# A change to a kernel

A Trainium2 kernel in Tile. Each change is traced through the code before it is run; then its result is given, and at the end why.

## The inputs

From the reference program:

~~~python
D_MODEL = 1024
BATCH = 1
SEQ = 1024
DEPTH = 1
EPS = 1e-6
A_HEAD_DIM = 64
A_HEADS_PER_GROUP = 4
A_GROUPS = ((128, 1), (512, 4), (2048, 16))
A_HEADS = A_HEADS_PER_GROUP * len(A_GROUPS)
A_WIDTH = A_HEADS * A_HEAD_DIM
A_OUT = A_HEADS_PER_GROUP * A_HEAD_DIM
A_ROT_DIM = A_HEAD_DIM // 4
A_ROPE_THETA = 500000.0
B_HEADS = 8
B_NOPE = 64
B_ROPE = 32
B_QK = B_NOPE + B_ROPE
B_V = 64
B_Q_RANK = 512
B_KV_RANK = 256
B_ROPE_THETA = 10000.0
B_BLOCK = 128
B_OUT = B_HEADS * B_V
D_FF = 4 * D_MODEL
IN_A = 3 * A_WIDTH
IN_B = B_Q_RANK + B_KV_RANK + B_ROPE
IN_G = 2 * D_MODEL
IN_TOTAL = IN_A + IN_B + IN_G
kernel_name = "hybrid_dilated_swa_mla_block"
_drawn_inputs = setup_inputs
def setup_inputs(seed: int = 0) -> dict:
    key = jax.random.key(seed)
    ks = jax.random.split(key, 18)
    f = jnp.float32
    def w(k, shape):
        return jax.random.normal(k, shape, f) * (shape[0] ** -0.5)
    def gain(k, n):
        return 1.0 + 0.05 * jax.random.normal(k, (n,), f)
    return {
        "x": jax.random.normal(ks[0], (BATCH, SEQ, D_MODEL), f),
        "norm_mix_pre": gain(ks[1], D_MODEL),
        "w_in": w(ks[2], (D_MODEL, IN_TOTAL)),
        "b_gate": 0.02 * jax.random.normal(ks[3], (IN_G,), f),
        "mla_q_norm": gain(ks[4], B_Q_RANK),
        "mla_w_uq": w(ks[5], (B_Q_RANK, B_HEADS * B_QK)),
        "mla_kv_norm": gain(ks[6], B_KV_RANK),
        "mla_w_ukv": w(ks[7], (B_KV_RANK, B_HEADS * (B_NOPE + B_V))),
        "w_o_a": w(ks[8], (A_OUT, D_MODEL)),
        "w_o_b": w(ks[9], (B_OUT, D_MODEL)),
        "w_out": w(ks[10], (D_MODEL, D_MODEL)),
        "norm_mix_post": gain(ks[11], D_MODEL),
        "norm_mlp_pre": gain(ks[12], D_MODEL),
        "w_ff1": w(ks[13], (D_MODEL, D_FF)),
        "w_ff2": w(ks[14], (D_FF, D_MODEL)),
        "norm_mlp_post": gain(ks[15], D_MODEL),
    }
def setup_inputs(seed=0):
    import zlib
    import numpy as np
    out = dict(_drawn_inputs(seed))
    spreads = {}
    factors = {'b_gate': 8.0}
    for name, (base, spread) in spreads.items():
        noise = np.random.default_rng([zlib.crc32(name.encode()), seed]).standard_normal(out[name].shape)
        drawn = base * np.exp(spread * noise) if base else spread * noise
        out[name] = __import__('jax').numpy.asarray(drawn.astype(out[name].dtype))
    for name, factor in factors.items():
        out[name] = (out[name] * factor).astype(out[name].dtype)
    return out
~~~

## The kernel

This version passes the check below. Parts that the changes do not touch are left out, as marked.

~~~python
from contextlib import ExitStack
import numpy as np
import concourse.bass as bass
import concourse.tile as tile
from concourse import mybir
from concourse.masks import make_identity
from concourse._compat import with_exitstack
F32 = mybir.dt.float32
F32R = mybir.dt.float32r
AF = mybir.ActivationFunctionType
ALU = mybir.AluOpType
AX = mybir.AxisListType
P = 128
S = 1024
D = 1024
KT = D // P
TT = S // P
EPS = 1e-6
BIG = 3.0e38
NEG = -1.0e30
HA = 64
NJ = 4
NQK = 384
QR, KVR, ROPE = 512, 256, 32
BH, BQK, BV = 8, 96, 64
A_SCALE = HA ** -0.5
B_SCALE = BQK ** -0.5
DFF = 4096
def f32(ap):
    return ap.bitcast(F32)
class Filler:
    def __init__(self, gen):
        self.gen, self.credit = gen, 0.0
    def run(self, ns):
        self.credit += ns
        while self.credit > 0 and self.gen is not None:
            try:
                self.credit -= next(self.gen)
            except StopIteration:
                self.gen = None
    def upto(self, there):
        while self.gen is not None and not there():
            try:
                next(self.gen)
            except StopIteration:
                self.gen = None
        self.credit = 0.0
@with_exitstack
def tile_hybrid_block(ctx: ExitStack, tc: tile.TileContext, a: dict):
    nc = tc.nc
    V, C, G, PE, SP = nc.vector, nc.scalar, nc.gpsimd, nc.tensor, nc.sync
    def pool(stack, name, side="left", **kw):
        return stack.enter_context(tc.tile_pool(name=name, bufs=1, side=side, reuse_waits="tile", **kw))
    def psum_pool(stack, name):
        return stack.enter_context(tc.tile_pool(name=name, bufs=1, space=bass.MemoryType.PSUM, reuse_waits="tile"))
    ctx.enter_context(tc.manual_schedule())
    const = pool(ctx, "const")
    dram = ctx.enter_context(tc.tile_pool(name="dram", bufs=1, space=bass.MemoryType.DRAM))
    zg = [dram.tile([P, S], F32, name=f"zg{i}") for i in range(2 * KT)]
    hd = [dram.tile([P, D], F32, name=f"hd{i}") for i in range(TT)]
    ud = [dram.tile([P, S], F32, name=f"ud{i}") for i in range(DFF // P)]
    st_ps = ExitStack()
    ps = [psum_pool(st_ps, "psP")]
    def wide(name, tag="w", bufs=1):
        return ps[0].tile([P, 1024], F32, tag=tag, name=name, bufs=bufs)
    nbank = {}
    def bank(name, tag="n", bufs=None):
        return ps[0].tile([P, 512], F32, tag=tag, name=name, bufs=bufs or nbank[tag])
    def split(hi, lo, src, sub=None):
        C.copy(hi, src)
        (sub or V).tensor_sub(lo, src, f32(hi))
    def mm3(out, lhs, rhs, first, last):
        (lh, ll), (rh, rl) = lhs, rhs
        PE.matmul(out, lh, rh, start=first, stop=False)
        PE.matmul(out, lh, rl, start=False, stop=False)
        PE.matmul(out, ll, rh, start=False, stop=last)
    class Seven:
        def __init__(self, fetch, b, first, rest, parts, tmp, work, nz=4):
            self.load, self.b, self.first, self.rest, self.parts = fetch, b, first, rest, parts
            self.tmp, self.work, self.nz = tmp, work, nz
            self.raw, self.ops, self.s1 = {}, {}, {}
        def fetch(self, u, *es):
            for e in es:
                self.raw[u, e] = self.load(u, e)
        def blocks(self, u):
            return [self.raw[u, e][:, c:c + 512] for e in range(2) for c in (0, 512)]
        def take(self, u, name, src):
            self.ops[name, u] = self.parts(src)
        def first_parts(self, u):
            self.take(u, "a11", self.raw[u, 0][:, :512])
            self.take(u, "a12", self.raw[u, 0][:, 512:])
        def times(self, out, u, name, b, first, last):
            wh, wl = self.ops.pop((name, u))
            for k in range(4):
                c = slice(k * P, (k + 1) * P)
                bh, bl = self.b[b](k)
                PE.matmul(out, wh[:, c], bh, start=first and k == 0, stop=False, skip_group_check=True)
                PE.matmul(out, wh[:, c], bl, start=False, stop=False, skip_group_check=True)
                PE.matmul(out, wl[:, c], bh, start=False, stop=k == 3, skip_group_check=True)
        def p1(self, u):
            z = bank("ps_z1", "n", self.nz)
            self.times(z, u, "a11", "b11", True, True)
            self.s1[u] = [z]
        def keep1(self, u):
            self.s1[u].append(self.work())
            C.copy(self.s1[u][1], self.s1[u][0])
        def p2(self, u):
            self.times(self.s1[u][0], u, "a12", "b21", False, True)
        def sums(self, u, new=None):
            a11, _, a21, a22 = self.blocks(u)
            new = new or self.tmp
            s1, s2 = new(), new()
            V.tensor_add(s1, a21, a22)
            V.tensor_sub(s2, s1, a11)
            return s1, s2
        def sum_parts(self, u, s1, s2):
            self.take(u, "s2", s2)
            self.take(u, "s1", s1)
        def all_parts(self, u, x):
            if x:
                self.take(u, "a11", self.raw[u, 0][:, :512])
            s1, s2 = self.sums(u)
            yield
            self.sum_parts(u, s1, s2)
            yield
            if x:
                self.take(u, "a12", self.raw[u, 0][:, 512:])
            yield from self.late_parts(u, s2)
        def late_parts(self, u, s2):
            a11, a12, a21, a22 = self.blocks(u)
            s3, s4 = self.tmp(), self.tmp()
            V.tensor_sub(s3, a11, a21)
            V.tensor_sub(s4, a12, s2)
            yield
            self.take(u, "s3", s3)
            self.take(u, "s4", s4)
            yield
            self.take(u, "a22", a22)
            yield
# ... lines 140 to 168 left out
    HD = KT // 2
    gpre = const.tile([P, KT], F32, name="gpre")
    SP.dma_start(gpre, a["g_pre"])
    ident = const.tile([P, P], F32, name="ident")
    make_identity(nc, ident)
    mhalf = const.tile([P, TT], F32, name="mhalf")
    G.memset(mhalf, -0.5)
    ones = const.tile([P, 1], F32, name="ones")
    G.memset(ones, 1.0)
    bgate = const.tile([P, 2 * KT], F32, name="bgate")
    glat = const.tile([P, 6], F32, name="glat")
    r = const.tile([P, TT], F32, name="r")
    rkv = const.tile([P, TT], F32, name="rkv")
    rq = const.tile([P, TT], F32, name="rq")
    r1 = const.tile([P, TT], F32, name="r1")
    r2 = const.tile([P, TT], F32, name="r2")
    kpe = const.tile([P, TT, ROPE], F32, name="kpe")
    def rsqrt(out, v):
        G.tensor_tensor(out, v, mhalf[:, :v.shape[1]], op=ALU.pow)
    vd = dram.tile([S, 6 * 192], F32, name="vd")
    rx = [dram.tile([192, S], F32, name=f"rx{i}") for i in range(2)]
    nx = dram.tile([1152, S], F32, name="nx")
    lat = [dram.tile([P, S], F32, name=f"lat{i}") for i in range(6)]
    st_oA, st_oB = ExitStack(), ExitStack()
    oA_pool = pool(st_oA, "oA", "right")
    oA = oA_pool.tile([P, 2, S], F32, name="oA")
    oA4 = [oA[:, i, c:c + 512] for i in range(2) for c in (0, 512)]
    st_x = ExitStack()
    X = {}
    def open_x(*names):
        for n in names:
            px_ = pool(st_x, f"x_{n}", "right")
            X[n] = [px_.tile([P, HD, 512], F32R, name=f"x_{n}{c}") for c in "hl"]
    open_x("b21", "b22", "t1", "b11")
    QUARTER = {(0, 0): "b11", (0, 1): "t1", (1, 0): "b21", (1, 1): "b22"}
# ... lines 204 to 206 left out
    pwk = pool(st_p, "pwk")
    pop = pool(st_p, "pop")
    st_0 = ExitStack()
    p0 = pool(st_0, "p0", "right")
    xrow = [p0.tile([P, D], F32, name=f"xrow{t}") for t in range(TT)]
    rbc = p0.tile([P, 2, 512], F32, name="rbc")
    vos = oA.rearrange("p k t -> p (k t)")
    G.memset(vos[:, :1728], 1.0)
    def fetch_p(src):
        raw = praw.tile([P, 1024], F32, tag="raw", name="raw_p", bufs=4)[:, :src.shape[-1]]
        SP.dma_start(raw, src)
        return raw
    def op_p(src, sub=G):
        n = src.shape[-1]
        hi, lo = [pop.tile([P, 512], F32R, tag="op", name="op_p", bufs=17)[:, :n] for _ in range(2)]
        split(hi, lo, src, sub)
        return hi, lo
    def work_p():
        return oA4.pop() if last_unit else pwk.tile([P, 512], F32, tag="wk", name="wk", bufs=16)
    def tmp_p():
        return ptS.tile([P, 512], F32, tag="tS", name="tS_p", bufs=8)
    halves = [slice(0, 512), slice(512, S)]
    NV = (384, 416)
    xraw, wv = [], {}
    last_unit = []
    def fetch_v(i, m):
        n = 2 * NV[i]
        wv[i, m] = fetch_p(a[f"w_v{i + 1}"][:, m * n:(m + 1) * n])
    def parts_v(i, m):
        n = NV[i]
        raw = wv.pop((i, m))
        return [op_p(raw[:, c:c + n]) for c in (0, n)]
    row = lambda t: SP.dma_start(xrow[t], a["x"][t * P:(t + 1) * P, :])
    for k in range(KT):
        xraw.append([work_p() for _ in halves])
# ... lines 242 to 252 left out
    ss = const.tile([P, TT], F32, name="ss")
    def square(t):
        if t % 2:
            C.activation(xrow[t], xrow[t], AF.Square, accum_out=ss[:, t:t + 1])
        else:
            V.tensor_tensor_reduce(out=xrow[t], in0=xrow[t], in1=xrow[t], scale=1.0, scalar=0.0,
                                   op0=ALU.mult, op1=ALU.add, accum_out=ss[:, t:t + 1])
    w1, w2 = [], []
    for k in range(KT):
        i, kk = divmod(k, HD)
        for j in range(2):
            hi, lo = X[QUARTER[i, j]]
            C.activation(hi[:, kk], xraw[k][j], AF.Copy, scale=gpre[:, k:k + 1])
            V.scalar_tensor_tensor(lo[:, kk], xraw[k][j], gpre[:, k:k + 1], f32(hi[:, kk]),
                                   op0=ALU.mult, op1=ALU.subtract)
            if k % 2 == 0 and j == 0:
                w1 += parts_v(0, k // 2)
        if k > 1:
# ... lines 271 to 275 left out
    def project(tiles, out, w, n):
        for k in range(KT):
            for t in tiles:
                hi, lo = X[QUARTER[k // HD, t // HD]]
                c = slice(t % HD * P, t % HD * P + P)
                mm3(out[t][:, :n], (hi[:, k % HD, c], lo[:, k % HD, c]), w[k], k == 0, k == KT - 1)
    def store_v(t, pp, i, scale):
        vo = vos[:, t % 3 * 576:t % 3 * 576 + 576]
        v4 = vo.rearrange("p (c u d) -> p c u d", c=3, u=3)
        C.activation(v4[:, :, 0:3:2, :], pp[:, :384].rearrange("p (c e d) -> p c e d", c=3, e=2), AF.Copy, scale=scale)
        SP.dma_start(vd[t * P:(t + 1) * P, i * 576:i * 576 + 576], vo)
# ... lines 287 to 314 left out
    def store_2(t, scale):
        store_v(t, out2[t], 1, scale)
        C.activation(kpe[:, t, :], out2[t][:, 384:416], AF.Copy, scale=scale)
    NU = 17
# ... lines 319 to 353 left out
    def put(u, e, j, z):
        tok = halves[j]
        if u < 2:
            done[e, j] = z
            if (1 - e, j) in done:
                z1, z2 = done.pop((0, j)), done.pop((1, j))
                o = [tmp_p() for _ in range(4)]
                cos, sin = tabs[0][j], tabs[1][j]
# ... lines 362 to 372 left out
        if u < 6:
            n = (2 * (u - 2) + e) * P
            SP.dma_start(nx[n:n + P, tok], z)
        elif u < 9:
            i = min(u - 6, 1)
            if u < 8 and e == j:
                C.activation(sums[i][j], z, AF.Square)
            else:
# ... lines 381 to 391 left out
    def put_first(u, z):
        o = work_p()
        C.copy(o, z)
        put(u, 0, 0, o)
    proj.work, proj.first, proj.rest = work_p, put_first, put
    def mean_square(i, rank, out):
        pp = bank("ps_st", "n", 2)
        for t in range(TT):
            PE.matmul(pp[:, t:t + 1], sums[i][t // 4][:, t % 4 * P:t % 4 * P + P], ones, start=True, stop=True)
        V.tensor_scalar(out, pp[:, :TT], 1.0 / rank, EPS, op0=ALU.mult, op1=ALU.add)
        rsqrt(out, out)
# ... lines 403 to 441 left out
    def fetch(src, rp=pw, bufs=4):
        raw = rp.tile([P, 1024], F32, tag="raw", name="raw", bufs=bufs)
        m = src.shape[-1]
        SP.dma_start(raw[:, :m], src)
        return raw[:, :m]
    def parts(raw, tag="W", size=768, bufs=8, sub=G):
        m = raw.shape[-1]
        hi = pw.tile([P, size], F32R, tag=tag, name=f"{tag}h", bufs=bufs)
        lo = pw.tile([P, size], F32R, tag=tag, name=f"{tag}l", bufs=bufs)
        split(hi[:, :m], lo[:, :m], raw, sub)
        return hi, lo
    def parts_g(raw, sub=G):
        return parts(raw, "wg", 1024, 4, sub)
    def tokens(ap, g, b):
        if g == 0:
            return ap[:, b * P:(b + 1) * P]
        d = 4 if g == 1 else 8
        v = ap.rearrange("p (i d) -> p d i", d=d)
        if g == 1:
            return v[:, b // 2, (b % 2) * P:(b % 2 + 1) * P]
        return v[:, b, :]
    QT, KTt, vt = {}, {}, {}
    def load_qk(j, g):
        for s_, (d, tag) in enumerate(((QT, "Q"), (KTt, "K"))):
            t_ = pqk.tile([HA + 1, S], F32, tag=tag, name=tag, bufs=5)
            d[j, g] = t_
            u = 6 * j + 3 * s_ + g
            for i in range(2):
                SP.dma_start(t_[8 * i:8 * i + 8], rx[i][8 * u:8 * u + 8])
            SP.dma_start(t_[16:HA], nx[48 * u:48 * u + 48])
        chores.append(lambda: G.memset(KTt[j, g][HA:HA + 1], -1.0))
    def load_v(g, pr):
        t_ = pa.tile([P, TT, 192], F32, tag="v", name="v", bufs=3)
        vt[g, pr] = t_
        c = (2 * g + pr) * 192
        src = vd[:, c:c + 192]
        if g == 0:
            SP.dma_start(t_, src.rearrange("(b p) c -> p b c", p=P))
        elif g == 1:
            src = src.rearrange("(h p d) c -> p d h c", h=2, d=4)
            for d in range(4):
                SP.dma_start(t_[:, 2 * d:2 * d + 2], src[:, d])
        else:
            SP.dma_start(t_, src.rearrange("(p b) c -> p b c", b=TT))
    chores = []
    load_qk(0, 0)
    q_raw = {}
    Qtok = pb.tile([P, TT, BH * BQK], F32, name="Qtok")
    def fetch_q(i):
        o = (3072, 4096, 3072, 4608)[i]
        q_raw[i] = Qtok.rearrange("p t c -> p (t c)")[:, o:o + 1024].rearrange("p (k t) -> p k t", k=4)
        for k in range(4):
            SP.dma_start(q_raw[i][:, k], lat[2 + k][:, i * 256:(i + 1) * 256])
    def parts_q(i):
        qp = [pw.tile([P, 1024], F32R, tag="wg", name="qp", bufs=4).rearrange("p (k t) -> p k t", k=4) for _ in range(2)]
        split(*qp, q_raw.pop(i), G if i else V)
        return qp
    w_uq = [fetch(a["w_uq"][:, k * 768:k * 768 + 768]) for k in range(4)]
    fetch_q(0)
    madd, m01, padd, p01 = [pmask.tile([P, n], F32, name=f"mask{i}") for i, n in enumerate((256, 512, P, P))]
    cb = p1.tile([P, TT, 32], F32, name="cb")
    sb = p1.tile([P, TT, 32], F32, name="sb")
# ... lines 504 to 506 left out
    SP.dma_start(cb, a["cos_b"])
    SP.dma_start(sb, a["sin_b"])
    load_qk(0, 2)
    for t_, n in ((padd, "par_add"), (m01, "band_01"), (p01, "par_01")):
        SP.dma_start(t_, a[n])
    wuq = [parts(x, sub=V if i == 3 else G) for i, x in enumerate(w_uq)]
    while chores:
        chores.pop(0)()
    chores += [lambda: load_v(0, 0), lambda: load_v(1, 0), lambda: load_v(2, 0), lambda: load_qk(1, 0), lambda: load_qk(1, 1)]
    chores += [lambda x=x: SP.dma_start(*x) for x in leave]
    def band(b, n):
        return (64 if b == 0 else 0), (192 if b == n - 1 else 256)
    def other(ap, g, b):
        n = TT if g == 0 else 2
        bb = b if g == 0 else b % 2
        lo, hi = band(bb, n)
        t0 = bb * P - 64 + lo
        if g == 0:
            return ap[:, t0:t0 + hi - lo]
        return ap.rearrange("p (i d) -> p d i", d=4)[:, b // 2, t0:t0 + hi - lo]
    def rounded(j, g):
        qh = pr_.tile([HA, S], F32R, tag="qh", name="qh", bufs=2)
        kh = pr_.tile([HA, S], F32R, tag="kh", name="kh", bufs=2)
        (V.tensor_copy if j or g else C.copy)(qh, QT[j, g][0:HA])
        C.copy(kh, KTt[j, g][0:HA])
        return qh, kh
    mgs = {}
    def maxima(j, g, b0, qh, kh):
# ... lines 535 to 546 left out
        for b, dst, mask, m in todo:
            junk = pa.tile([P, 256], F32, tag="junk", name="junk", bufs=1)
            V.tensor_tensor_reduce(out=junk[:, :m], in0=dst, in1=mask, scale=1.0, scalar=-BIG,
                                   op0=ALU.add, op1=ALU.max, accum_out=mgs[j][:, g, b:b + 1])
    def shift_a(j, g):
        row = QT[j, 0][HA:HA + 1]
        for hf in range(2):
            pm = bank("ps_mT")
            for b in range(4):
                PE.transpose(pm[0:HA + 1, b * P:(b + 1) * P],
                             mgs[j][:, g, hf * 4 + b:hf * 4 + b + 1].to_broadcast([P, HA + 1]), ident)
            src = pm[HA:HA + 1, :]
            if g == 0:
                C.copy(row[:, hf * 512:hf * 512 + 512], src)
            else:
                d = 4 if g == 1 else 8
                mine = row.rearrange("p (i d) -> p i d", d=d)[:, :, hf * d // 2:(hf + 1) * d // 2]
                V.tensor_max(mine, src.rearrange("p (d i) -> p i d", d=d // 2), mine)
    def shifts(j):
        mgs[j] = pa.tile([P, 3, TT], F32, tag="mg", name="mg", bufs=2)
        for g in range(3):
            for n, b in enumerate(range(0, TT, 2 if g < 2 else 4)):
                if n == 0:
                    now = near.pop()
                maxima(j, g, b, *now)
                if b + 4 == TT and g < 2:
                    near.append(rounded(j, g + 1))
                if g and n == 1:
                    shift_a(j, g - 1)
                yield 420 if j else 800
        yield 800
        shift_a(j, 2)
        if j + 1 < NJ:
            near.append(rounded(j + 1, 0))
        yield 2500
        C.copy(QT[j, 1][HA:HA + 1], QT[j, 0][HA:HA + 1])
        V.tensor_copy(QT[j, 2][HA:HA + 1], QT[j, 0][HA:HA + 1])
    def attend_a(j):
        pr, e = divmod(j, 2)
        po = wide("ps_oA")
        seen = set()
        def pv(g, b, rhs, out, bk):
            PE.matmul(out, vt[g, pr][:, b, e * 64:e * 64 + P], rhs, start=bk not in seen, stop=False, skip_group_check=True)
            seen.add(bk)
        def scores(g, b0):
            pq = bank("ps_sA")
            pt = pa.tile([P, 512], F32, tag="pA", name="pA", bufs=4)
            q, k = QT[j, g], KTt[j, g]
            if g < 2:
                n = TT if g == 0 else 2
# ... lines 597 to 638 left out
        for g, b0 in [(g, b) for g in range(2) for b in range(0, TT, 2)] + [(2, 0), (2, 4)]:
            late.append((g, b0, scores(g, b0)))
            yield 420
            if len(late) > 2:
                values(*late.pop(0))
        for l in late:
            yield 420
            values(*l)
        mine, its = (slice(0, 64), slice(64, 128)) if e == 0 else (slice(64, 128), slice(0, 64))
        C.copy(oA[mine, pr], po[mine])
        if e == 0:
            Lp[0] = pw.tile([P, 1024], F32, tag="raw", name="Lp", bufs=4)
        V.tensor_copy(Lp[0][mine], po[its])
        if e == 1:
            L = Lp[0]
            def norm(c):
                n = slice(c, c + P)
                V.reciprocal(L[:, n], L[:, n])
                G.tensor_mul(oA[:, pr, n], oA[:, pr, n], L[:, n])
            chores.extend(lambda c=c: norm(c) for c in range(0, S, P))
    Lp = [None]
    kvh = pkv.tile([P, 2, S], F32R, name="kvh")
    kvl = pkv.tile([P, 2, S], F32R, name="kvl")
    def rope_b(v, c, s, n):
        t1 = p1.tile([P, n, 32], F32, tag="rb", name="rb1", bufs=2)
        t2 = p1.tile([P, n, 32], F32, tag="rc", name="rb2", bufs=1)
        G.tensor_mul(t1, v, c)
        G.tensor_mul(t2[:, :, 0:16], v[:, :, 16:32], s[:, :, 0:16])
        G.tensor_mul(t2[:, :, 16:32], v[:, :, 0:16], s[:, :, 16:32])
        G.tensor_add(v, t1, t2)
    NB = 5
    ready = []
    def query_steps():
# ... lines 672 to 688 left out
        for t in range(TT):
            i = t // 2
            if t % 2 == 0 and i + 1 < 4:
                qps.append(parts_q(i + 1))
            if t % 2 == 0 and i + 2 < 4:
                fetch_q(i + 2)
            if t == 5:
                wu.append(fetch(a["w_uk"]))
            if t == 6:
                wu.append(fetch(a["w_uv"]))
                wu[0] = parts_g(wu[0])
            for c in range(2 if t < 6 else 1):
                yield from four(t, c)
# ... lines 702 to 710 left out
        queries_b(0, 0)
        yield 430
        yield from four(7, 1)
        queries_b(0, 1)
        yield 430
        ready.append(True)
        yield 0
        wu[1] = parts_g(wu[1], V)
        yield 1300
        for b in range(NB):
            values_b(0, b, "n")
            yield 420
    ups = Filler(query_steps())
    def latents_kv():
        raws = [fetch(lat[i]) for i in range(2)]
        def times_r(j):
            pr = bank("ps_r")
            for t in range(4):
                PE.transpose(pr[:, t * P:(t + 1) * P], rkv[:, 4 * j + t:4 * j + t + 1].to_broadcast([P, P]), ident)
            for i in range(2):
                V.tensor_mul(raws[i][:, halves[j]], raws[i][:, halves[j]], pr)
        chores.extend(lambda j=j: times_r(j) for j in range(2))
        chores.extend(lambda i=i: split(kvh[:, i], kvl[:, i], raws[i], G) for i in range(2))
    NR = BQK + 1
    stK = ExitStack()
    KTh, KTl, QTh, QTl, mxp = [], [], [], [], []
    toks = halves
    wu = []
    pk_ = pool(stK, "pk")
    def open_b():
        mxp.append(pk_)
        for n, d, q in (("KTh", KTh, 2), ("KTl", KTl, 2), ("QTh", QTh, 1), ("QTl", QTl, 1)):
            d += [pk_.tile([NR, S], F32R, name=f"{n}{i}") for i in range(q)]
        for i in range(2):
            G.memset(f32(KTh[i][96:97]), -1.0)
            G.memset(f32(KTl[i][96:97]), 0.0)
        G.memset(f32(QTl[0][96:97]), 0.0)
    def third_b():
        pk_ = pool(stK, "pk3")
        for n, d in (("QTh", QTh), ("QTl", QTl)):
            d.append(pk_.tile([NR, S], F32R, name=f"{n}1"))
        G.memset(f32(QTl[1][96:97]), 0.0)
        for n, d, x in (("KTh", KTh, -1.0), ("KTl", KTl, 0.0)):
            d.append(pk_.tile([NR, S], F32R, name=f"{n}2"))
            G.memset(f32(d[2][96:97]), x)
    vB, vpool = {}, []
    def keys_b(pr, hf, tag="d"):
        tok = slice(hf * 512, hf * 512 + 512)
        pp = bank("ps_kB", tag)
        for k in range(2):
            o = slice(k * 512 + pr * P, k * 512 + pr * P + P)
            mm3(pp, (wu[0][0][:, o], wu[0][1][:, o]), (kvh[:, k, tok], kvl[:, k, tok]), k == 0, k == 1)
        def take(e):
            i = (2 * pr + e) % 3
            split(KTh[i][0:64, tok], KTl[i][0:64, tok], pp[e * 64:e * 64 + 64])
        return take
    def queries_b(h, hf):
        e = h % 2
        tok = slice(hf * 512, hf * 512 + 512)
        pq = bank("ps_qB", "d")
        for t in range(4):
            PE.transpose(pq[0:BQK, t * P:(t + 1) * P], Qtok[:, hf * 4 + t, h * BQK:(h + 1) * BQK], ident)
        split(QTh[e][0:BQK, tok], QTl[e][0:BQK, tok], pq[0:BQK])
    mx = {}
    def max_b(h, t):
        if t == 0:
            mx[h] = mxp[0].tile([P, 2, TT], F32, tag="mx", name="mx", bufs=2)
        for hf in range(2):
            pq = bank("ps_mB", "d")
            PE.matmul(pq, QTh[h % 2][0:BQK, t * P:(t + 1) * P],
                      KTh[h % 3][0:BQK, hf * 512:hf * 512 + 512], start=True, stop=True)
            V.reduce_max(mx[h][:, hf, t:t + 1], pq, axis=AX.X)
        if t == TT - 1:
            V.tensor_max(mx[h][:, 0], mx[h][:, 0], mx[h][:, 1])
    def shift_b(h, hf):
        pq = bank("ps_mBT", "d")
        for t in range(4):
            PE.transpose(pq[0:NR, t * P:(t + 1) * P], mx[h][:, 0, hf * 4 + t:hf * 4 + t + 1].to_broadcast([P, NR]), ident)
        C.copy(QTh[h % 2][96:97, hf * 512:hf * 512 + 512], pq[96:97])
    def kpe_b(hf):
        pq = bank("ps_kpe", "d")
        for t in range(4):
            PE.transpose(pq[0:ROPE, t * P:t * P + P], kpe[:, 4 * hf + t, :], ident)
        split(KTh[0][64:96, toks[hf]], KTl[0][64:96, toks[hf]], pq[0:ROPE])
        for x in (KTh, KTl):
            G.tensor_copy(x[1][64:96, toks[hf]], x[0][64:96, toks[hf]])
    def first_b():
        yield 0
        for t in range(TT):
            max_b(0, t)
            yield 0
        yield 0
        for hf in range(2):
            shift_b(0, hf)
        yield 0
    def values_b(bt, b, tag="d"):
        pp = bank("ps_vB", tag)
        for k in range(2):
            o = slice(k * 512 + bt * 256, k * 512 + bt * 256 + 256)
            tok = slice(b * P, (b + 1) * P)
            mm3(pp[:, :256], (kvh[:, k, tok], kvl[:, k, tok]), (wu[1][0][:, o], wu[1][1][:, o]), k == 0, k == 1)
        for u in range(2):
            i, bufs = (0, 2 * NB) if (b < NB if bt == 0 else u == 1 and 0 < b <= NB) else (1, 24 - 2 * NB)
            vtile = vpool[i].tile([P, 2, 192], F32R, tag="vB", name=f"vB_{bt}_{b}_{u}", bufs=bufs)
            vB[2 * bt + u, b] = vtile
            G.memset(f32(vtile[:, 0, 64:128]), 1.0)
            G.memset(f32(vtile[:, 1, 64:128]), 0.0)
            dst = vtile.rearrange("p s (c d) -> p s c d", d=64)[:, :, 0:3:2, :]
            src = pp[:, u * 128:u * 128 + 128].rearrange("p (e d) -> p e d", e=2)
            split(dst[:, 0], dst[:, 1], src)
    open_b()
    near = [rounded(0, 0)]
    for ns in shifts(0):
        ups.run(ns)
        if chores:
            chores.pop(0)()
    for j in range(NJ):
        if j + 1 < NJ:
            nxt = shifts(j + 1)
        else:
            ups.upto(lambda: ready)
            stR.close()
            vpool.append(pool(stK, "pv"))
            nxt = first_b()
        for i, ns in enumerate(attend_a(j)):
            if i == 5 and j + 1 < NJ:
                load_qk(j + 1, 2)
            if j + 2 < NJ and i in (8, 10):
                load_qk(j + 2, i // 2 - 4)
            ns = max(ns, next(nxt, 0))
            if j == 1 and i == 6:
                latents_kv()
            if j == 1 and i in (7, 11):
                load_v({7: 0, 11: 1}[i], 1)
            if chores and (j < 2 or i % 2 and i < 10):
                chores.pop(0)()
            ups.run(ns)
        if j == 1:
            load_v(2, 1)
        for ns in nxt:
            ups.run(ns)
# ... lines 852 to 859 left out
    oB = oB_pool.tile([P, 4, S], F32, name="oB")
# ... lines 861 to 863 left out
    def scores_b(h, b, hf, on_act):
# ... lines 865 to 867 left out
        pf = pm_.tile([P, 512], F32, tag="pf", name="pf", bufs=2)
        ph = pm_.tile([P, 512], F32R, tag="ph", name="ph", bufs=4)
        pl = pm_.tile([P, 512], F32R, tag="pl", name="pl", bufs=4)
        C.activation(pf, pq, AF.Exp, scale=B_SCALE)
        if on_act:
            C.copy(ph, pf)
        else:
            V.tensor_copy(ph, pf)
        G.tensor_sub(pl, pf, f32(ph))
        return ph, pl
    def end_b(h, hf, po):
        c = slice(hf * 512, hf * 512 + 512)
        mine, its = (slice(0, 64), slice(64, 128)) if h % 2 == 0 else (slice(64, 128), slice(0, 64))
        if h % 2 == 0 and hf == 0:
            LpB[h // 2] = pw.tile([P, 1024], F32, tag="raw", name="LpB", bufs=4)
        C.copy(oB[mine, h // 2, c], po[mine])
        V.tensor_copy(LpB[h // 2][mine, c], po[its])
    def norm_b(pr, c, n=P, rows=slice(0, P)):
        c = slice(c * n, c * n + n)
        V.reciprocal(LpB[pr][rows, c], LpB[pr][rows, c])
        if rows.stop == P:
            V.tensor_mul(oB[:, pr, c], oB[:, pr, c], LpB[pr][:, c])
    LpB, pos, take = {}, {}, {}
    late = []
    def values_times(h, b, hf, ph, pl):
        if b == 0:
            pos[h, hf] = bank("ps_oB", "o", 2)
        o = slice((h % 2) * 64, (h % 2) * 64 + P)
        vtile = vB[h // 2, b]
        mm3(pos[h, hf], (vtile[:, 0, o], vtile[:, 1, o]), (ph, pl), b == 0, b == TT - 1)
        if b == TT - 1:
            end_b(h, hf, pos[h, hf])
    w_o = []
    oh, ol = {}, {}
    def parts_out(i, src, hi, lo):
        oh[i], ol[i] = hi, lo
        split(hi, lo, src)
    def halves_out(i, src):
        for hf in range(2):
            hi, lo = [pw.tile([P, 768], F32R, tag="W", name="ohw", bufs=8)[:, :512] for _ in range(2)]
            parts_out((i, hf), src[:, hf * 512:hf * 512 + 512], hi, lo)
    def wg_out(i, steps):
        wg = [pw.tile([P, 1024], F32R, tag="wg", name="ohg", bufs=4) for _ in range(2)]
        steps.append(lambda: parts_out(2 + i, oB[:, i], *wg))
    for h in range(BH):
# ... lines 913 to 925 left out
        else:
            wg_out(1, side[6])
            side[11].append(lambda: halves_out(4, oB[:, 2]))
            side[0].append(lambda: w_o.append(fetch(a["w_o"][0])))
            side[3].append(lambda: w_o.append(parts(w_o.pop())))
            side[4].append(lambda: w_o.append(fetch(a["w_o"][1])))
            side[13].append(lambda: w_o.append(parts(w_o.pop())))
            for c in range(TT):
                side[3 + c + c // 3].append(lambda c=c: norm_b(3, c, rows=slice(0, 64)))
        if h == 5:
            wg_out(0, side[5])
# ... lines 937 to 939 left out
        if h == 0:
            for i, d in enumerate((KTh, KTl)):
                side[7 + 4 * i].append(lambda d=d: C.copy(d[2][64:96], f32(d[0][64:96])))
            for b in range(NB, TT):
                side[b - NB].append(lambda b=b: values_b(0, b))
            for c in range(TT):
                side[TT + c].append(lambda: chores.pop(0)())
        if h == 2:
            for b in range(TT):
                side[2 * b + 1].append(lambda b=b: values_b(1, b))
        if h > 1:
            if not odd:
                for c in range(5):
                    side[11 + c].append(lambda c=c: norm_b(h // 2 - 1, c))
# ... lines 954 to 956 left out
        for i in range(2 * TT):
# ... lines 958 to 962 left out
            if len(late) > 3:
                values_times(*late.pop(0))
    for l in late:
        values_times(*l)
# ... lines 967 to 978 left out
    last_h = pg.tile([P, S], F32R, name="last_h")
    last_l = pg.tile([P, S], F32R, name="last_l")
    oh[5], ol[5] = last_h, last_l
    def signal(f, hf):
        tok = slice(hf * 512, hf * 512 + 512)
        sg = []
        for i in range(2):
            s_ = pg.tile([P, 512], F32, tag="sg", name="sg", bufs=12)
            SP.dma_start(s_, zg[2 * f + i][:, tok])
            sg.append(s_)
        return sg
    def sigmoids(f):
        for hf in range(2):
            for i, s_ in enumerate(sgs[f, hf]):
                C.activation(s_, s_, AF.Sigmoid, bias=bgate[:, i * KT + f:i * KT + f + 1])
    def parts_w(raw):
        hi, lo = [pg.tile([P, 768], F32R, tag="wo", name="wog", bufs=4) for _ in range(2)]
        split(hi, lo, raw, G)
        return hi, lo
# ... lines 998 to 1007 left out
    acth = act_pool.tile([P, KT, S], F32R, name="acth")
    actl = act_pool.tile([P, KT, S], F32R, name="actl")
    st_wo = ExitStack()
    pwo = pool(st_wo, "pwo", "right")
    def parts_o(raw, p, bufs, sub=G):
        hi = p.tile([P, 1024], F32R, tag="wo", name="woh", bufs=bufs)
        lo = p.tile([P, 1024], F32R, tag="wo", name="wol", bufs=bufs)
        split(hi, lo, raw, sub)
        return [(hi[:, :512], lo[:, :512]), (hi[:, 512:], lo[:, 512:])]
    def product(pp, f, hf, ks, w, first, last):
        tok = slice(hf * 512, hf * 512 + 512)
        for k in ks:
            c = slice(k * P, (k + 1) * P)
            o = (oh[k, hf], ol[k, hf]) if k == 4 else (oh[k][:, tok], ol[k][:, tok])
            mm3(pp, (w[0][:, c], w[1][:, c]), o, k == first, k == last)
    def mix(f, hf, pa_, pb_):
        tok = slice(hf * 512, hf * 512 + 512)
        sg = sgs.pop((f, hf))
        for i, pp in enumerate((pa_, pb_)):
            V.tensor_mul(sg[i], pp, sg[i])
        V.tensor_add(sg[0], sg[0], sg[1])
        C.copy(acth[:, f, tok], sg[0])
        G.tensor_sub(actl[:, f, tok], sg[0], f32(acth[:, f, tok]))
    wo = []
    pend = []
    def finish(f, w, pp):
        for hf in range(2):
            product(pp[hf][1], f, hf, range(5, 6), w, 2, 5)
            mix(f, hf, *pp[hf])
# ... lines 1037 to 1069 left out
    gain = pq_.tile([P, D], F32, name="gain")
    SP.dma_start(gain, a["g_mlp"].partition_broadcast(P))
    HF = DFF // 2 // P
    NOP = 17
    def fetch_f(src, p=None, tag="raw", bufs=4):
        raw = (p or pq_).tile([P, 1024], F32, tag=tag, name="raw_f", bufs=bufs)
        SP.dma_start(raw, src)
        return raw
    def op_parts(src, sub=G):
        hi = pq_.tile([P, 512], F32R, tag="op", name="oph", bufs=NOP)
        lo = pq_.tile([P, 512], F32R, tag="op", name="opl", bufs=NOP)
        split(hi, lo, src, sub)
        return hi, lo
    stO = ExitStack()
    po_ = pool(stO, "po")
    gpost = po_.tile([P, D], F32, name="gpost")
    sq = const.tile([P, 4, TT], F32, name="sq")
    SP.dma_start(gpost, a["g_post"].partition_broadcast(P))
    h1 = [po_.tile([P, 512], F32, name=f"h1_{t}") for t in range(TT)]
    wo1 = []
    xts = {}
    def out_mm(nh, t, w):
        tok = slice(t * P, (t + 1) * P)
        pp = bank("ps_mix", "n", 4)
        for k in range(KT):
            mm3(pp, (acth[:, k, tok], actl[:, k, tok]), w[k], k == 0, k == KT - 1)
        return pp
    def mean_rsqrt(out, i, t):
        s1 = slice(t, t + 1)
        V.tensor_scalar(sq[:, i, s1], sq[:, i, s1], 1.0 / D, EPS, op0=ALU.mult, op1=ALU.add)
        rsqrt(out[:, s1], sq[:, i, s1])
    def junk():
        return po_.tile([P, D], F32, tag="junk", name="junk2")
    def residual(t, pp, eng):
        s1 = slice(t, t + 1)
        o = po_.tile([P, 512], F32, tag="o2", name="o2", bufs=1)
        V.scalar_tensor_tensor(h1[t], h1[t], r1[:, s1], gpost[:, :512], op0=ALU.mult, op1=ALU.mult)
        eng.tensor_add(xts[t][:, :512], h1[t], xts[t][:, :512])
        V.scalar_tensor_tensor(o, pp, r1[:, s1], gpost[:, 512:], op0=ALU.mult, op1=ALU.mult)
        V.tensor_add(xts[t][:, 512:], o, xts[t][:, 512:])
        C.activation(junk(), xts[t], AF.Square, accum_out=sq[:, 2, s1])
        SP.dma_start(hd[t], xts[t])
    def norm_h(t):
        V.scalar_tensor_tensor(xts[t], xts[t], r2[:, t:t + 1], gain, op0=ALU.mult, op1=ALU.mult)
    def turn_h(t, xt):
        pt = wide("ps_hT", bufs=2)
        for k in range(KT):
            PE.transpose(pt[:, k * P:(k + 1) * P], xt[:, k * P:(k + 1) * P], ident)
        return pt.rearrange("p (k t) -> p k t", k=KT)
    def keep(t, src, k0=0):
        tok = slice(t * P, (t + 1) * P)
        C.copy(acth[:, k0:, tok], src[:, k0:])
        return lambda: V.tensor_sub(actl[:, k0:, tok], src[:, k0:], f32(acth[:, k0:, tok]))
    for t in range(TT):
        pp = out_mm(0, t, wo)
        if t == TT - 1:
            for i in range(2):
                wo1 += parts_o(fetch_o[i], pwo, 8, V)
        C.copy(h1[t], pp)
        C.activation(pp, pp, AF.Square, accum_out=sq[:, 0, t:t + 1])
        if t in (1, 3):
# ... lines 1131 to 1135 left out
    def fetch_x(t):
        xts[t] = fetch_f(a["x"][t * P:(t + 1) * P, :], tag="x")
    def tmp(tag="tS", bufs=8):
        return pw_.tile([P, 512], F32, tag=tag, name=tag, bufs=bufs)
    def work():
        return tmp("wk", 7)
    def act_tile():
        return pq_.tile([P, 512], F32, tag="uo", name="uo", bufs=4)
    def half(i, j):
        tok = slice(j * 512, j * 512 + 512)
        return lambda k: (acth[:, i * HD + k, tok], actl[:, i * HD + k, tok])
    def relu2(f, e, j, z):
        o = act_tile()
        V.scalar_tensor_tensor(o, z, 0.0, z, op0=ALU.max, op1=ALU.mult)
        SP.dma_start(ud[f + e * HF][:, j * 512:j * 512 + 512], o)
    def out_1(f, z):
        o = act_tile()
        C.activation(o, z, AF.Relu)
        def square():
            V.tensor_mul(o, o, o)
            SP.dma_start(ud[f][:, :512], o)
        return square
# ... lines 1158 to 1163 left out
    def whole_b(b, i):
        tk = slice(b * P, (b + 1) * P)
        r_ = sq4(tmp())
        G.tensor_add(r_, f32(acth[:, i * HD:(i + 1) * HD, tk]), f32(actl[:, i * HD:(i + 1) * HD, tk]))
        return r_
    def copy_12(src):
        t3 = sq4(tmp())
        C.copy(t3, src[:, :HD])
        return t3
    def spread(t, src, t3, r11, r21):
# ... lines 1174 to 1189 left out
    for t in range(TT + 4):
# ... lines 1191 to 1202 left out
        if 3 <= t < TT + 3:
            src = turn_h(t - 3, xts.pop(t - 3))
            turned[t - 3] = src
            if t > TT and t - 3 > HD + 1:
                b12.append(copy_12(src))
            low = keep(t - 3, src, 0 if t - 3 < HD else HD)
# ... lines 1209 to 1211 left out
        if 1 <= t <= TT:
            residual(t - 1, pps.pop(t - 1), V if loads else G)
        if low and t < TT:
            low()
        if t == TT:
# ... lines 1217 to 1220 left out
            Th = [pT_.tile([P, HD, 512], F32R, name=f"Th{i}") for i in range(3)]
            Tl = [pT_.tile([P, HD, 512], F32R, name=f"Tl{i}") for i in range(3)]
# ... lines 1223 to 1232 left out
        if 1 <= t <= TT:
            mean_rsqrt(r2, 2, t - 1)
        if low and t == TT:
            low()
        if TT <= t:
            if t == TT + 3:
                outs = [out_1(f, ff1.s1[f][0]) for f in range(4)]
            again = spread(t - 4, turned.pop(t - 4), b12.pop(0), *again)
            if t == TT:
                ff1.sum_parts(0, *ff1.sums(0, work))
            if low and t > TT:
                low()
            for out in outs:
# ... lines 1246 to 1255 left out
    CHUNKS = [[0]] + [[c, c + 1] for c in range(1, HF - 1, 2)] + [[HF - 1]]
    NCH = len(CHUNKS) - 1
    ru, rw, ts, tt = {}, {}, {}, {}
    ops2 = {}
    def fetch_2(c, i):
        if i < 2 * len(CHUNKS[c]):
            f = CHUNKS[c][i // 2] + (i % 2) * HF
            even = c % 2 == 0
            ru[c, i] = fetch_f(ud[f], *((pq_, "x") if even else (p2_, "ru")))
            rw[c, i] = fetch_f(a["w_ff2"][f * P:(f + 1) * P, :], *((pq_, "raw") if even else (p2_, "rw")))
    ORDER = (1, 6, 5, 2, 3, 7, 4)
# ... lines 1267 to 1293 left out
    NOW = 10
    steps2 = [(c, n) for c in range(NCH) for n in ORDER]
    def ready_2(i):
# ... lines 1297 to 1300 left out
        src = [parts_2(c, n, p) for p in range(len(CHUNKS[c]))]
        right = (pq_, "op", NOP) if c == 0 and n in (1, 6) else (p2_, "opw", NOW)
        todo = []
        for p in range(len(src)):
            for x, (q, tag, bufs), eng in zip(src[p], ((pq_, "op", NOP), right), (V, G)):
                hi = q.tile([P, 512], F32R, tag=tag, name="oph", bufs=bufs)
                lo = q.tile([P, 512], F32R, tag=tag, name="opl", bufs=bufs)
                C.copy(hi, x)
                todo.append((eng, hi, lo, x))
            ops2[c, n, p] = [(t_[1], t_[2]) for t_ in todo[-2:]]
# ... lines 1311 to 1334 left out
    R1, R5, R6 = [p2_.tile([P, HD, 512], F32, name=f"R{i}") for i in (1, 5, 6)]
    R23, R47 = [p2_.tile([P, HD, D], F32, name=f"R{i}") for i in (23, 47)]
    R = {1: R1, 5: R5, 6: R6, 2: R23[:, :, :512], 3: R23[:, :, 512:], 4: R47[:, :, :512], 7: R47[:, :, 512:]}
# ... lines 1338 to 1340 left out
    def product_2(c, n, b, py, first=True):
        for p in range(len(CHUNKS[c])):
            (lh, ll), (rh, rl) = ops2[c, n, p]
            col = slice(b * P, (b + 1) * P)
            out = py[:, (b % 2) * 512:(b % 2) * 512 + 512]
            for l, r_, e in ((lh, rh, 0), (lh, rl, 1), (ll, rh, 2)):
                PE.matmul(out, l[:, col], r_, start=first and p == 0 and e == 0, stop=p == len(CHUNKS[c]) - 1 and e == 2,
                          skip_group_check=True)
    sf = const.tile([P, 3, TT], F32, name="sf")
    hres = {}
    def end_sum(t, y, h=None):
        j = p2_.tile([P, D], F32, tag="junk", name="j2")
        c = slice(0, D) if h is None else slice(h * 512, h * 512 + 512)
        C.activation(j[:, c], y[:, c], AF.Square, accum_out=sf[:, h or 0, t:t + 1])
    def end_scale(t):
        s1 = slice(t, t + 1)
        if t == TT - 1:
            V.tensor_add(sf[:, 0, s1], sf[:, 0, s1], sf[:, 1, s1])
        V.tensor_scalar(sf[:, 0, s1], sf[:, 0, s1], 1.0 / D, EPS, op0=ALU.mult, op1=ALU.add)
        rsqrt(sf[:, 2, s1], sf[:, 0, s1])
    def end_norm(t, c):
        y = ys[t]
        V.scalar_tensor_tensor(y[:, c], y[:, c], sf[:, 2, t:t + 1], gain[:, c], op0=ALU.mult, op1=ALU.mult)
    def end_store(t, c, eng):
        y = ys[t]
        eng.tensor_add(y[:, c], y[:, c], hres[t][:, c])
        SP.dma_start(a["out"][t * P:(t + 1) * P, c], y[:, c])
    def both(eng, x, y):
        eng.tensor_add(x, x, y)
    uo, wo2 = {}, {}
    def parts_u(c, j):
        n = slice(j * 512, j * 512 + 512)
        uo[j] = [op_parts(ru[c, i][:, n], V) for i in range(2)]
    def parts_w2(c):
        for i in range(2):
            for nh in range(2):
                x = rw[c, i][:, nh * 512:nh * 512 + 512]
                hi, lo = [p2_.tile([P, 512], F32R, tag="opw", name="oph", bufs=NOW) for _ in range(2)]
                split(hi, lo, x, G)
                wo2[i, nh] = hi, lo
    for i, (c, n) in enumerate(steps2):
# ... lines 1382 to 1385 left out
        for j in range(2):
# ... lines 1387 to 1391 left out
            if c:
                V.tensor_add(acc, acc, py2)
            elif j:
                V.tensor_copy(acc, py2)
            else:
                C.copy(acc, py2)
            next(more, None)
        if k < 4:
# ... lines 1400 to 1426 left out
        py = wide("ps_y", bufs=4)
# ... lines 1428 to 1450 left out
def _tables():
    pos = np.arange(S, dtype=np.float32)
    def cs(theta, rot):
        half = rot // 2
        inv = np.float32(theta) ** (-(np.arange(half, dtype=np.float32) * np.float32(2.0) / np.float32(rot)))
        ang = (pos[:, None] * inv.astype(np.float32)[None, :]).astype(np.float64)
        c, s = np.cos(ang).astype(np.float32), np.sin(ang).astype(np.float32)
        lay = lambda x: np.ascontiguousarray(x.reshape(TT, P, rot).transpose(1, 0, 2))
        return c, s, lay(np.concatenate([c, c], 1)), lay(np.concatenate([-s, s], 1))
    ca, sa = cs(500000.0, 16)[:2]
    _, _, cb, sb = cs(10000.0, ROPE)
    rot = np.stack([np.tile(x.T, (P // 8, 1)) for x in (ca, sa)])
# ... lines 1463 to 1467 left out
    return {
        "rot_a": rot, "cos_b": cb, "sin_b": sb,
        "band_add": np.where(band, f(0), f(NEG)).astype(f),
        "band_01": np.tile(band.astype(f), (1, 2)),
# ... lines 1472 to 1474 left out
def _kmajor(w, n):
    k, m = w.shape
    return np.ascontiguousarray(w.reshape(k // P, P, m // n, n).transpose(2, 1, 0, 3).reshape(m // n, P, (k // P) * n))
def _layout(i):
# ... lines 1479 to 1482 left out
    cols = np.arange(w_in.shape[1])
    base = [s * 768 + (g * 4 + j) * HA for j in range(NJ) for s in range(2) for g in range(3)]
    x1, x2, rest = [np.concatenate([cols[b + c:b + e] for b in base]) for c, e in ((0, 8), (8, 16), (16, HA))]
    units = []
# ... lines 1487 to 1512 left out
def kernel(**inputs):
# ... lines 1514 to 1517 left out
    for name, v in _layout({k: np.asarray(v) for k, v in inputs.items()}).items():
        arrays[f"in_{name}"] = v
        aps[name] = nc.dram_tensor(f"in_{name}", v.shape, mybir.dt.from_np(v.dtype), kind="ExternalInput").ap()
    aps["out"] = nc.dram_tensor("out_0", (S, D), F32, kind="ExternalOutput").ap()
# ... lines 1522 to 1526 left out
~~~

## The check

Each version is built for the chip and then run in the instruction-level simulator with its race detector on. The run must end, and the outputs must be finite and agree with the reference within bounds. A version can fail by a data race, a semaphore race, a deadlock, NaN or inf, wrong values, a read of memory that it has not written, or a refusal by the build. The simulator fills memory that was never written with NaN and refuses most reads of bytes that still belong to an earlier tile. Tile gives a tile its slot at its first write; tiles of one tag take their slots in the order in which the code first writes them, while other ready work may be reordered; a deadlock over slots is found when the kernel is built.

## Change 1, to the kernel above

~~~diff
--- before.py
+++ after.py
@@ -469,7 +469,7 @@
             for i in range(2):
                 SP.dma_start(t_[8 * i:8 * i + 8], rx[i][8 * u:8 * u + 8])
             SP.dma_start(t_[16:HA], nx[48 * u:48 * u + 48])
-        chores.append(lambda: G.memset(KTt[j, g][HA:HA + 1], -1.0))
+        soon.append(lambda: G.memset(KTt[j, g][HA:HA + 1], -1.0))
     def load_v(g, pr):
         t_ = pa.tile([P, TT, 192], F32, tag="v", name="v", bufs=3)
         vt[g, pr] = t_
@@ -483,7 +483,7 @@
                 SP.dma_start(t_[:, 2 * d:2 * d + 2], src[:, d])
         else:
             SP.dma_start(t_, src.rearrange("(p b) c -> p b c", b=TT))
-    chores = []
+    chores, soon = [], []
     load_qk(0, 0)
     q_raw = {}
     Qtok = pb.tile([P, TT, BH * BQK], F32, name="Qtok")
@@ -510,8 +510,8 @@
     for t_, n in ((padd, "par_add"), (m01, "band_01"), (p01, "par_01")):
         SP.dma_start(t_, a[n])
     wuq = [parts(x, sub=V if i == 3 else G) for i, x in enumerate(w_uq)]
-    while chores:
-        chores.pop(0)()
+    while soon:
+        soon.pop(0)()
     chores += [lambda: load_v(0, 0), lambda: load_v(1, 0), lambda: load_v(2, 0), lambda: load_qk(1, 0), lambda: load_qk(1, 1)]
     chores += [lambda x=x: SP.dma_start(*x) for x in leave]
     def band(b, n):
@@ -562,6 +562,8 @@
                 d = 4 if g == 1 else 8
                 mine = row.rearrange("p (i d) -> p i d", d=d)[:, :, hf * d // 2:(hf + 1) * d // 2]
                 V.tensor_max(mine, src.rearrange("p (d i) -> p i d", d=d // 2), mine)
+    def rows(j, g):
+        C.copy(QT[j, g][HA:HA + 1], QT[j, 0][HA:HA + 1])
     def shifts(j):
         mgs[j] = pa.tile([P, 3, TT], F32, tag="mg", name="mg", bufs=2)
         for g in range(3):
@@ -579,8 +581,9 @@
         if j + 1 < NJ:
             near.append(rounded(j + 1, 0))
         yield 2500
-        C.copy(QT[j, 1][HA:HA + 1], QT[j, 0][HA:HA + 1])
-        V.tensor_copy(QT[j, 2][HA:HA + 1], QT[j, 0][HA:HA + 1])
+        if not j:
+            rows(j, 1)
+            rows(j, 2)
     def attend_a(j):
         pr, e = divmod(j, 2)
         po = wide("ps_oA")
@@ -714,8 +717,8 @@
         queries_b(0, 1)
         yield 430
         ready.append(True)
-        yield 0
-        wu[1] = parts_g(wu[1], V)
+        yield 840
+        wu[1] = parts_g(wu[1])
         yield 1300
         for b in range(NB):
             values_b(0, b, "n")
@@ -796,6 +799,7 @@
             G.tensor_copy(x[1][64:96, toks[hf]], x[0][64:96, toks[hf]])
     def first_b():
         yield 0
+        yield 0
         for t in range(TT):
             max_b(0, t)
             yield 0
@@ -822,7 +826,9 @@
     near = [rounded(0, 0)]
     for ns in shifts(0):
         ups.run(ns)
-        if chores:
+        if soon:
+            soon.pop(0)()
+        elif chores:
             chores.pop(0)()
     for j in range(NJ):
         if j + 1 < NJ:
@@ -833,6 +839,8 @@
             vpool.append(pool(stK, "pv"))
             nxt = first_b()
         for i, ns in enumerate(attend_a(j)):
+            if i in (2, 5) and j:
+                rows(j, i // 2)
             if i == 5 and j + 1 < NJ:
                 load_qk(j + 1, 2)
             if j + 2 < NJ and i in (8, 10):
@@ -842,7 +850,9 @@
                 latents_kv()
             if j == 1 and i in (7, 11):
                 load_v({7: 0, 11: 1}[i], 1)
-            if chores and (j < 2 or i % 2 and i < 10):
+            if soon:
+                soon.pop(0)()
+            elif chores and (j < 2 or i % 2 and 2 * j - 4 < i < 10):
                 chores.pop(0)()
             ups.run(ns)
         if j == 1:
~~~

### Trace

1. The hunks, in diff order.
 - `load_qk`: the memset of row 64 of `KTt[j, g]` goes to `soon` instead of `chores`.
 - `chores, soon = [], []`: a second list.
 - The drain before the main loops empties `soon`.
 - `rows(j, g)`: ScalarE copy of partition 64, `QT[j, 0]` to `QT[j, g]`.
 - `shifts`: copies to groups 1 and 2 stay only for j = 0; the group 2 copy moves from VectorE to ScalarE.
 - `query_steps`: `yield 0` becomes `yield 840`; `parts_g(wu[1])` subtracts on GpSimd (tags "wg", "raw").
 - `first_b`: one more `yield 0`.
 - `shifts(0)` loop: pops `soon`, else `chores`.
 - Main loop: `rows(j, i // 2)` at i = 2 and 5 for j > 0.
 - Main loop: `soon` before `chores`, with a narrower condition.

2. Trips of `attend_a`. The printed loop has 8 + 2 = 10 score trips, each with `yield 420`. `if len(late) > 2` leaves two entries, and `for l in late` yields twice more. That is 12 bodies, i = 0..11. scores(0,·) come before bodies 0..3, scores(1,·) before 4..7, scores(2,·) before 8 and 9. The body of `scores` is partly left out; the printed part has `q, k = QT[j, g], KTt[j, g]`.

3. Is row 64 of `QT[j, 1]` written before it is read? `rows(j, 1)` is issued in body 2, and the first scores(1,0) come when the generator resumes after body 3. `rows(j, 2)` is issued in body 5, with scores(2,0) after body 7. Both writes precede their reads in the code, so Tile records each as read-after-write. `rounded` reads only `[0:HA]`, so nothing printed reads the row earlier. For j = 0 both copies finish inside `shifts(0)`.

4. Is the source row final and still alive? `shift_a(j, 2)` runs in `shifts(j)`, which `for ns in nxt` exhausts before `attend_a(j)`. Tag "Q" has `bufs=5`. In load order tile (j, g) is number 3j + g, so (j+1, 2) is number 3j + 5 and takes the slot of 3j, which is `QT[j, 0]`. That load sits in body 5, the same body as `rows(j, 2)`. The text puts `if i in (2, 5) and j: rows(j, i // 2)` ahead of `if i == 5 and j + 1 < NJ: load_qk(j + 1, 2)`. The DMA into the slot is therefore ordered after the ScalarE copy, and the copy waits for nothing issued later.

5. Later loads: (j+2, 0) in body 8 takes the slot of (j, 1), whose last scores precede body 7. (j+2, 1) in body 10 takes the slot of (j, 2), whose last scores precede body 9. The destinations of `rows` are written well before either.

6. Operand legality. `C.copy` reads and writes one partition starting at 64, fp32 SBUF, the shape the old group 1 copy had. `parts_g(wu[1])` has both inputs in SBUF, so GpSimd does not touch PSUM.

7. The K row memset. `load_qk(0, ·)` calls fill `soon`, and `while soon` drains it. In `shifts(0)` there are 4 + 4 + 2 + 2 = 12 trips. Trips 0..2 run the `load_v` chores, trip 3 `load_qk(1, 0)`, trip 4 its memset, trip 5 `load_qk(1, 1)`, trip 6 its memset, and trips 7..11 can pop up to five further chores. `rounded(1, 0)` is issued as the generator resumes after trip 10, when the load exists. In the main loop, bodies 5, 8 and 10 append and pop the memset in the same body. (3, 2), loaded at j = 2, gets its -1 row in that body, long before j = 3 reads it.

8. `leave` is filled in lines left out. Do its DMAs still precede the overwriting of any source? Five pops remain in `shifts(0)` and nine in j = 0 (12 minus three for `soon`), so up to 14 entries go out before the `C.copy(oA[mine, pr], ...)` that ends `attend_a(0)`. `oA4` has only four slices for `work_p`. The number itself is unseen.

9. Is `chores` empty when the last eight norms are added? This matters because h = 0 does `side[TT + c].append(lambda: chores.pop(0)())` exactly eight times. At j = 1, `latents_kv` adds four in body 6; with the earlier list spent, pops fall in bodies 6, 7, 9 and 11 (5, 8 and 10 serve `soon`). Pops before that body number 10 + 9 + 5 = 24, against 5 plus the length of `leave`; 19 entries would fit. The end of `attend_a(1)` adds eight norms. At j = 2 the condition gives i = 1, 3, 5, 7, 9, but body 5 serves `soon`, so four go. At j = 3 `2 < i < 10` odd gives 3, 5, 7, 9, four more. Exactly eight are drained, then eight are added. No chore is lost and no pop meets an empty list.

10. Tag "raw", `bufs=4`. `Lp` of pair 0 now lives until j = 3, body 9, against body 5 before. At the end of `attend_a(2)` the live tiles can be that `Lp`, `w_uv` and the new `Lp`: three. `w_uk` ends at `wu[0] = parts_g(wu[0])`. The closure holds `L = Lp[0]`, so rebinding does not redirect a norm.

11. The two `raws` tiles are now split in bodies 9 and 11 rather than about 8 and 9. Could the fetch of `w_uv` find `Lp`, both `raws` and `w_uk` all live? That needs t = 6 of `query_steps` before body 9 of j = 1. Credit by body 8 is 11300 + 7500 + 9·420 = 22580, and twelve `four` calls come first. Their cost is left out. Each makes plausibly 12 matmuls of 384 columns, about 160 ns apiece by the Trainium skill's TensorE page (N/2.4 + 2.5), so about 1950 each and 23400 in all. That lies past 22580, by a margin of roughly 800. From body 9 on one `raws` tile is released, and four slots suffice.

12. `kvh` is written by those splits. `keys_b` belongs to steps after the t loop, with fifteen or more `four` calls spent, later than body 11 of j = 1.

13. `yield 840` after `ready.append(True)`: `upto` ignores the value and sets credit to 0. If `run` arrives during j = 2, the 840 only keeps `values_b` further from a still empty `vpool`. At j = 3, 1300 + 5·420 fits in 12·420 = 5040 of credit. `wu[1]` is rebound before `values_b` reads it.

14. `first_b` now has 2 + 8 + 1 + 1 = 12 yields for 12 bodies. `max_b(0, t)` falls in bodies 2..9 and `shift_b` before body 11, all ahead of the h loop. Each "d" bank is read right after it is written.

15. Weighing. The riskiest new access is `rows(j, 2)` reading `QT[j, 0]` in the body that reloads that slot; the DMA into the slot is ordered after the ScalarE copy. The queue counts come out exact. What remains is the unseen cost of `four` against the four "raw" slots, and the unseen `leave`. The forecast is a pass.

Verdict before the run: it passes the check (chance of passing: 86 in 100).

### Result

The version passed the check.

## Why change 1 passed

A near version read memory that it had not written, or went out of bounds:

~~~text
RuntimeError: Attempt to read data for sbuf tensor K_4769 (id: 776) accessed memory that's potentially conflicting with
  - K_4102 (line 466, id: 669)
~~~

From that version to this one:

~~~diff
--- before.py
+++ after.py
@@ -470,5 +470,5 @@
                 SP.dma_start(t_[8 * i:8 * i + 8], rx[i][8 * u:8 * u + 8])
             SP.dma_start(t_[16:HA], nx[48 * u:48 * u + 48])
-        chores.append(lambda: G.memset(KTt[j, g][HA:HA + 1], -1.0))
+        soon.append(lambda: G.memset(KTt[j, g][HA:HA + 1], -1.0))
     def load_v(g, pr):
         t_ = pa.tile([P, TT, 192], F32, tag="v", name="v", bufs=3)
@@ -484,5 +484,5 @@
         else:
             SP.dma_start(t_, src.rearrange("(p b) c -> p b c", b=TT))
-    chores = []
+    chores, soon = [], []
     load_qk(0, 0)
     q_raw = {}
@@ -511,6 +511,6 @@
         SP.dma_start(t_, a[n])
     wuq = [parts(x, sub=V if i == 3 else G) for i, x in enumerate(w_uq)]
-    while chores:
-        chores.pop(0)()
+    while soon:
+        soon.pop(0)()
     chores += [lambda: load_v(0, 0), lambda: load_v(1, 0), lambda: load_v(2, 0), lambda: load_qk(1, 0), lambda: load_qk(1, 1)]
     chores += [lambda x=x: SP.dma_start(*x) for x in leave]
@@ -827,5 +827,7 @@
     for ns in shifts(0):
         ups.run(ns)
-        if chores:
+        if soon:
+            soon.pop(0)()
+        elif chores:
             chores.pop(0)()
     for j in range(NJ):
@@ -849,5 +851,7 @@
             if j == 1 and i in (7, 11):
                 load_v({7: 0, 11: 1}[i], 1)
-            if chores and (j < 2 or i % 2 and 2 * j - 4 < i < 10):
+            if soon:
+                soon.pop(0)()
+            elif chores and (j < 2 or i % 2 and 2 * j - 4 < i < 10):
                 chores.pop(0)()
             ups.run(ns)
~~~

The sensitive place is row 64 of each K tile, which `scores` reads, by its printed operands, through `k = KTt[j, g]`. The DMAs of `load_qk` fill rows 0..63; only the queued `G.memset(KTt[j, g][HA:HA + 1], -1.0)` fills row 64.

In the near version that memset shares `chores`. Tile (3, 2) is loaded at j = 2, body 5, behind the eight norms appended after `attend_a(1)`. With nothing else left in the list it is the ninth entry. The narrowed condition pops five at j = 2 (1, 3, 5, 7, 9) and four at j = 3 (3, 5, 7, 9), so the memset comes in body 9, after scores(2, 0), issued before body 8. Row 64 then still belongs to the slot's earlier tile. With `bufs=5`, tile 11 reuses the slot of tile 6, (2, 0). The message names two K tiles; that they are these is likely.

The original kernel also popped at j = 3, body 1, so its ninth pop fell in body 7, one body in time. This version keeps the row right with `if soon: soon.pop(0)()`, in the body that loads the tile. The deciding rule, that the simulator refuses most reads of bytes that still belong to an earlier tile, comes from the message and the stated check.

On a chip. No chip run of this version is shown, and a pass in the simulator leaves that open.

The trace in hindsight. The forecast was right. Step 7 decided it: (3, 2) "gets its -1 row in that body". It did not count what one shared list would do, and step 15 ranked `rows(j, 2)` as riskiest instead, though its order does hold.

Step 14 is false in "`shift_b` before body 11": the call is made by `next(nxt, 0)` inside body 11. It still precedes the h loop.

Steps 8 and 9 rested on the unseen `leave`, step 11 on a guessed cost of `four`, and step 12's "fifteen or more" on left-out lines; the printed t loop shows 14. The pass settles that the "raw" slots suffice and that no pop meets an empty list. It does not give the cost of `four`.

To carry over. When a change thins the pops of a shared first-in first-out work list, count the pops up to each queued write whose tile has a fixed reader, here the last K row behind eight norms, and compare with the body of its first read.
